# A change to a kernel

A Trainium2 kernel in Tile. Each change is traced through the code before it is run; then its result is given, and at the end why.

## The inputs

From the reference program:

~~~python
D_MODEL = 2048
BATCH = 1
SEQ = 512
DEPTH = 1
CHUNK = 64
D_MIX = D_MODEL
D_LRU = D_MIX // 2
D_POOL = D_MIX - D_LRU
LRU_HEADS = 16
LRU_HEAD_DIM = D_LRU // LRU_HEADS
CONV_WIDTH = 4
LRU_C = 8.0
POOL_WINDOWS = (2, 4, 8, 16)
POOL_GROUPS = len(POOL_WINDOWS)
POOL_GROUP_DIM = D_POOL // POOL_GROUPS
D_FF = ((8 * D_MODEL + 3 * 256 - 1) // (3 * 256)) * 256
N_MOD = 6
EPS = 1e-6
kernel_name = "hybrid_rglru_pool_swiglu_adaln"
_drawn_inputs = setup_inputs
def setup_inputs(seed: int = 0) -> dict:
    key = jax.random.key(seed)
    ks = jax.random.split(key, 24)
    f32 = jnp.float32
    nrm = lambda k, shape, s: jax.random.normal(k, shape, f32) * s
    a0 = jax.random.uniform(ks[12], (DEPTH, D_LRU), f32, 0.9, 0.999)
    s0 = a0 ** (1.0 / LRU_C)
    lam = jnp.log(s0) - jnp.log1p(-s0)
    return {
        "x": nrm(ks[0], (BATCH, SEQ, D_MODEL), 1.0),
        "c": nrm(ks[1], (BATCH, D_MODEL), 1.0),
        "w_ada": nrm(ks[2], (DEPTH, D_MODEL, N_MOD * D_MODEL), 0.5 * D_MODEL ** -0.5),
        "b_ada": nrm(ks[3], (DEPTH, N_MOD * D_MODEL), 0.02),
        "g_norm_mix": 1.0 + nrm(ks[4], (DEPTH, D_MODEL), 0.05),
        "w_in": nrm(ks[5], (DEPTH, D_MODEL, 2 * D_LRU + D_POOL), D_MODEL ** -0.5),
        "w_conv": nrm(ks[6], (DEPTH, CONV_WIDTH, D_LRU), CONV_WIDTH ** -0.5),
        "b_conv": nrm(ks[7], (DEPTH, D_LRU), 0.02),
        "w_rg_a": nrm(ks[8], (DEPTH, LRU_HEADS, LRU_HEAD_DIM, LRU_HEAD_DIM), LRU_HEAD_DIM ** -0.5),
        "b_rg_a": nrm(ks[9], (DEPTH, D_LRU), 0.02),
        "w_rg_i": nrm(ks[10], (DEPTH, LRU_HEADS, LRU_HEAD_DIM, LRU_HEAD_DIM), LRU_HEAD_DIM ** -0.5),
        "b_rg_i": nrm(ks[11], (DEPTH, D_LRU), 0.02),
        "lru_lambda": lam,
        "w_pool": nrm(ks[13], (DEPTH, POOL_GROUPS, POOL_GROUP_DIM, POOL_GROUP_DIM), POOL_GROUP_DIM ** -0.5),
        "ls_pool": 1.0 + nrm(ks[14], (DEPTH, POOL_GROUPS, POOL_GROUP_DIM), 0.1),
        "w_out": nrm(ks[15], (DEPTH, D_MIX, D_MODEL), D_MIX ** -0.5),
        "g_norm_ffn": 1.0 + nrm(ks[16], (DEPTH, D_MODEL), 0.05),
        "w_ffn_gate": nrm(ks[17], (DEPTH, D_MODEL, D_FF), D_MODEL ** -0.5),
        "w_ffn_up": nrm(ks[18], (DEPTH, D_MODEL, D_FF), D_MODEL ** -0.5),
        "w_ffn_down": nrm(ks[19], (DEPTH, D_FF, D_MODEL), D_FF ** -0.5),
        "g_norm_final": 1.0 + nrm(ks[20], (D_MODEL,), 0.05),
    }
def setup_inputs(seed=0):
    import zlib
    import numpy as np
    out = dict(_drawn_inputs(seed))
    spreads = {}
    factors = {'g_norm_mix': 3.609,
     'b_conv': 4.122,
     'b_rg_a': 25.373,
     'b_rg_i': 8.0,
     'ls_pool': 2.951,
     'g_norm_ffn': 3.991}
    for name, (base, spread) in spreads.items():
        noise = np.random.default_rng([zlib.crc32(name.encode()), seed]).standard_normal(out[name].shape)
        drawn = base * np.exp(spread * noise) if base else spread * noise
        out[name] = __import__('jax').numpy.asarray(drawn.astype(out[name].dtype))
    for name, factor in factors.items():
        out[name] = (out[name] * factor).astype(out[name].dtype)
    return out
~~~

## The kernel

This version passes the check below.

~~~python
from collections import deque
from contextlib import ExitStack
import concourse.bass as bass
import concourse.tile as tile
from concourse import mybir
from concourse._compat import with_exitstack
from concourse.masks import make_identity
F32 = mybir.dt.float32
F32R = mybir.dt.float32r
I32 = mybir.dt.int32
AF = mybir.ActivationFunctionType
ALU = mybir.AluOpType
P = 128
D = 2048
T = 512
NT = T // P
KD = D // P
DL = D // 2
NL = DL // P
HD = 64
DFF = 5632
KF = DFF // P
CW = 4
EPS = 1e-6
WINDOWS = (2, 4, 8, 16)
PADW = 16
GELU_C0 = 0.7978845608028654
GELU_C1 = GELU_C0 * 0.044715
ADA_CHUNKS = (1, 1, 2, 2, 2, 2, 2, 2, 2)
GROUP_ENDS = (1, 2, 4, 6, 10, 16)
LOOKAHEAD = 2
RATE_A = 0.5
HELD = 6
EARLY = 0.65
RATE_B = 2.0
RATE_C = 2.6
RATE_D = 1.5
FFN_BLOCKS = (6, 6, 6, 6, 6, 6, 6, 2)
@with_exitstack
def hybrid_trunk(ctx: ExitStack, tc: tile.TileContext, a: dict, out: bass.AP):
    nc = tc.nc
    ctx.enter_context(nc.allow_non_contiguous_dma(reason="parameter rows"))
    const = ctx.enter_context(tc.tile_pool(name="const", bufs=1))
    pool = ctx.enter_context(tc.tile_pool(name="pool", bufs=1))
    psum = ctx.enter_context(tc.tile_pool(name="psum", bufs=1, space=bass.MemoryType.PSUM))
    ctx.enter_context(tc.manual_schedule())
    ids = iter(range(1 << 20))
    def blk(dt=F32):
        return pool.tile([P, PADW + T], dt, tag="blk", bufs=70, name=f"b{next(ids)}")[:, 0:T]
    def padded():
        return pool.tile([P, PADW + T], F32, tag="blk", bufs=70, name=f"b{next(ids)}")
    def stage(tag, bufs, n0, n1, dt=F32):
        t = pool.tile([P, 1024], dt, tag=tag, bufs=bufs, name=f"{tag}{next(ids)}")
        return t[:, 0:n0 * n1].rearrange("p (a b) -> p a b", a=n0)
    def mmps():
        return psum.tile([P, 512], F32, tag="mm", bufs=8, name=f"mm{next(ids)}")
    def load(src, n0, n1):
        t = stage("raw", 6, n0, n1)
        nc.sync.dma_start(out=t, in_=src)
        return t
    def split_into(src, hi, lo):
        nc.scalar.activation(out=hi, in_=src, func=AF.Copy)
        nc.vector.tensor_tensor(out=lo, in0=src, in1=hi.bitcast(F32), op=ALU.subtract)
    def weights(src, n0, n1):
        raw = load(src, n0, n1)
        hi = stage("hi", 4, n0, n1, F32R)
        lo = stage("lo", 4, n0, n1, F32R)
        split_into(raw, hi, lo)
        return hi, lo
    def mm3(ps, l, r, start, stop):
        nc.tensor.matmul(ps, l[0], r[0], start=start, stop=False)
        nc.tensor.matmul(ps, l[0], r[1], start=False, stop=False)
        nc.tensor.matmul(ps, l[1], r[0], start=False, stop=stop)
    def split_new(src):
        hi, lo = blk(F32R), blk(F32R)
        split_into(src, hi, lo)
        return hi, lo
    ident = const.tile([P, P], F32, name="ident")
    make_identity(nc, ident)
    ones = const.tile([P, P], F32, name="ones")
    nc.vector.memset(ones, 1.0)
    ones_r = const.tile([P, P], F32R, name="ones_r")
    nc.vector.tensor_copy(out=ones_r, in_=ones)
    rows_c = const.tile([16, P], F32, name="rows_c")
    nc.scalar.dma_start(out=rows_c, in_=a["c"][0].rearrange("(r p) -> r p", p=P))
    rows_b = const.tile([72, P], F32, name="rows_b")
    nc.gpsimd.dma_start(out=rows_b[0:32, :], in_=a["w_conv"][0].rearrange("i (r p) -> (i r) p", p=P))
    nc.gpsimd.dma_start(out=rows_b[32:40, :], in_=a["b_conv"][0].rearrange("(r p) -> r p", p=P))
    nc.gpsimd.dma_start(out=rows_b[40:48, :], in_=a["b_rg_a"][0].rearrange("(r p) -> r p", p=P))
    nc.gpsimd.dma_start(out=rows_b[48:56, :], in_=a["b_rg_i"][0].rearrange("(r p) -> r p", p=P))
    nc.gpsimd.dma_start(out=rows_b[56:64, :], in_=a["lru_lambda"][0].rearrange("(r p) -> r p", p=P))
    nc.gpsimd.dma_start(out=rows_b[64:72, :], in_=a["ls_pool"][0].rearrange("g (r p) -> (g r) p", p=P))
    rows_a = const.tile([96, P], F32, name="rows_a")
    b_ada = a["b_ada"][0].rearrange("(r p) -> r p", p=P)
    nc.gpsimd.dma_start(out=rows_a[0:32, :], in_=b_ada[0:32, :])
    nc.gpsimd.dma_start(out=rows_a[32:64, :], in_=b_ada[48:80, :])
    nc.gpsimd.dma_start(out=rows_a[64:80, :], in_=a["g_norm_mix"][0].rearrange("(r p) -> r p", p=P))
    nc.gpsimd.dma_start(out=rows_a[80:96, :], in_=a["g_norm_ffn"][0].rearrange("(r p) -> r p", p=P))
    c_act = const.tile([P, KD], F32, name="c_act")
    tp = mmps()
    nc.tensor.transpose(out=tp[:, 0:16], in_=rows_c, identity=ident[0:16, 0:16])
    nc.scalar.activation(out=c_act, in_=tp[:, 0:16], func=AF.Silu)
    cols_a = const.tile([P, 96], F32, name="cols_a")
    cols_b = const.tile([P, 72], F32, name="cols_b")
    def param_columns(rows, cols, n):
        tp = mmps()
        nc.tensor.transpose(out=tp[:, 0:n], in_=rows, identity=ident[0:n, 0:n])
        nc.vector.tensor_copy(out=cols, in_=tp[:, 0:n])
    def rstd_from(ss, n):
        def col(tag):
            return const.tile([P, NT], F32, tag="rs_" + tag, bufs=4, name=f"rs{tag}{next(ids)}")[:, 0:n]
        v, s, r, q, r2 = (col(x) for x in "vsrqo")
        nc.vector.reduce_sum(out=v, in_=ss, axis=mybir.AxisListType.X)
        nc.vector.tensor_scalar(out=v, in0=v, scalar1=1.0 / D, scalar2=EPS, op0=ALU.mult, op1=ALU.add)
        nc.scalar.activation(out=s, in_=v, func=AF.Sqrt)
        nc.vector.reciprocal(out=r, in_=s)
        nc.vector.tensor_tensor(out=q, in0=r, in1=r, op=ALU.mult)
        nc.vector.tensor_tensor(out=q, in0=q, in1=v, op=ALU.mult)
        nc.vector.tensor_scalar(out=q, in0=q, scalar1=-0.5, scalar2=1.5, op0=ALU.mult, op1=ALU.add)
        nc.vector.tensor_tensor(out=r2, in0=q, in1=r, op=ALU.mult)
        return r2
    x2 = a["x"][0]
    xs = [[None] * 4 for _ in range(NT)]
    ss1 = const.tile([P, NT, 4], F32, name="ss1")
    for t in range(NT):
        for q in range(4):
            xt = blk()
            nc.sync.dma_start(out=xt, in_=x2[t * P:(t + 1) * P, q * 512:(q + 1) * 512])
            xs[t][q] = xt
            junk = blk()
            nc.scalar.activation(out=junk, in_=xt, func=AF.Square, accum_out=ss1[:, t, q:q + 1])
    rstd1 = rstd_from(ss1, NT)
    def scale_x(q):
        for t in range(NT):
            nc.vector.tensor_scalar(out=xs[t][q], in0=xs[t][q], scalar1=rstd1[:, t:t + 1], scalar2=None, op0=ALU.mult)
    w_ada = a["w_ada"][0].rearrange("(ko p) (s n) -> p ko s n", p=P, s=6)
    sh = [const.tile([P, KD], F32, name=f"sh{i}") for i in range(2)]
    gs = [const.tile([P, KD], F32, name=f"gs{i}") for i in range(2)]
    def ada_fma(acc, w, k):
        col = c_act[:, k:k + 1]
        acc = acc[k % 2]
        if k < 2:
            nc.vector.tensor_scalar(out=acc, in0=w, scalar1=col, scalar2=None, op0=ALU.mult)
        else:
            nc.vector.scalar_tensor_tensor(out=acc, in0=w, scalar=col, in1=acc, op0=ALU.mult, op1=ALU.add)
    def ada_columns(which, k0, nk, delay=0):
        ncols = nk * P
        acc = [blk()[:, 0:2 * ncols] for _ in range(2)]
        nko = 512 // ncols
        for ko in range(0, KD, nko):
            w = stage("raw", 6, nko, 2 * ncols)
            for i in range(2):
                nc.sync.dma_start(out=w[:, :, i * ncols:(i + 1) * ncols],
                                  in_=w_ada[:, ko:ko + nko, 3 * which + i, k0 * P:k0 * P + ncols])
            for i in range(nko):
                ada_fma(acc, w[:, i, :], ko + i)
            yield
        for _ in range(delay):
            yield
        ps = mmps()
        for j in range(2 * nk):
            for i in range(2):
                nc.tensor.matmul(ps[:, j:j + 1], acc[i][:, j * P:(j + 1) * P], ones[:, 0:1], start=i == 0, stop=i == 1)
        b0 = which * 32
        g = gs[which][:, k0:k0 + nk]
        nc.vector.tensor_tensor(out=g, in0=ps[:, nk:2 * nk], in1=cols_a[:, b0 + 16 + k0:b0 + 16 + k0 + nk], op=ALU.add)
        gn = cols_a[:, 64 + 16 * which + k0:64 + 16 * which + k0 + nk]
        nc.vector.scalar_tensor_tensor(out=g, in0=g, scalar=1.0, in1=gn, op0=ALU.add, op1=ALU.mult)
        nc.vector.tensor_tensor(out=sh[which][:, k0:k0 + nk], in0=ps[:, 0:nk], in1=cols_a[:, b0 + k0:b0 + k0 + nk], op=ALU.add)
    def ada_rows(which, q, dst, delay=0):
        acc, bias = [blk(), blk()], blk()
        col = (which * 3 + 2) * D + q * 512
        nc.sync.dma_start(out=bias, in_=a["b_ada"][:, col:col + 512].broadcast_to([P, 512]))
        for ko in range(0, KD, 2):
            w = load(w_ada[:, ko:ko + 2, 3 * which + 2, q * 512:(q + 1) * 512], 2, 512)
            for i in range(2):
                ada_fma(acc, w[:, i, :], ko + i)
            yield
        nc.gpsimd.tensor_tensor(out=acc[0], in0=acc[0], in1=acc[1], op=ALU.add)
        yield
        hi, lo = split_new(acc[0])
        for _ in range(delay):
            yield
        ps = mmps()
        nc.tensor.matmul(ps, ones_r, hi, start=True, stop=False)
        nc.tensor.matmul(ps, ones_r, lo, start=False, stop=True)
        dst[q] = blk()
        nc.vector.tensor_tensor(out=dst[q], in0=ps, in1=bias, op=ALU.add)
    side = deque()
    credit = [0.0]
    def tick(rate):
        credit[0] += rate
        while credit[0] >= 1.0:
            credit[0] -= 1.0
            while side:
                if next(side[0], side) is not side:
                    break
                side.popleft()
    def finish_side():
        while side:
            for _ in side.popleft():
                pass
        credit[0] = 0.0
    pend = deque()
    deferred = []
    steps_at = {}
    slot_no = [None]
    def at(slot, fn, *args):
        steps_at.setdefault(slot, []).append((fn, args))
    def after(n, fn):
        deferred.append([n, fn])
    def run_next():
        run, w = pend.popleft()
        run(*w)
        for d in list(deferred):
            d[0] -= 1
            if d[0] <= 0:
                deferred.remove(d)
                d[1]()
    def push(src, n0, n1, run, rate=0.0):
        if slot_no[0] is not None:
            for fn, args in steps_at.pop(slot_no[0], []):
                fn(*args)
            slot_no[0] += 1
        tick(rate)
        pend.append((run, weights(src, n0, n1)))
        if len(pend) > LOOKAHEAD:
            run_next()
    def drain():
        while pend:
            run_next()
    w_in = a["w_in"][0].rearrange("(ko p) n -> p ko n", p=P)
    h = [None] * KD
    def make_h(k):
        ps = mmps()
        for t in range(NT):
            nc.tensor.transpose(out=ps[:, t * P:(t + 1) * P], in_=xs[t][k // 4][:, (k % 4) * P:(k % 4 + 1) * P], identity=ident)
        hi, lo, full = blk(F32R), blk(F32R), blk()
        nc.scalar.activation(out=full, in_=ps, func=AF.Identity, scale=gs[0][:, k:k + 1], bias=sh[0][:, k:k + 1])
        split_into(full, hi, lo)
        h[k] = (hi, lo)
    proj = {}
    held = {n: mmps() for n in range(HELD)}
    def held_job(k0, nk, n0, m):
        def run(hi, lo):
            for k in range(nk):
                for j in range(m):
                    mm3(held[n0 + j], (hi[:, k, j * P:(j + 1) * P], lo[:, k, j * P:(j + 1) * P]), h[k0 + k],
                        k0 + k == 0, k0 + k == KD - 1)
            if k0 + nk == KD:
                for n in range(n0, n0 + m):
                    proj[n] = blk()
                    nc.scalar.activation(out=proj[n], in_=held.pop(n), func=AF.Copy)
        return w_in[:, k0:k0 + nk, n0 * P:(n0 + m) * P], nk, m * P, run
    def group_job(k0, nk, n0, m):
        def run(hi, lo):
            for j in range(m):
                n = n0 + j
                ps = mmps()
                for k in range(nk):
                    mm3(ps, (hi[:, k, j * P:(j + 1) * P], lo[:, k, j * P:(j + 1) * P]), h[k0 + k], k == 0, k == nk - 1)
                if k0 == 0:
                    if n < NL:
                        proj[n] = blk()
                    else:
                        pd = padded()
                        nc.gpsimd.memset(pd[:, 0:PADW], 0.0)
                        proj[n] = pd
                    nc.scalar.activation(out=proj[n][:, -T:], in_=ps, func=AF.Copy)
                else:
                    dst = proj[n][:, -T:]
                    nc.vector.tensor_tensor(out=dst, in0=ps, in1=dst, op=ALU.add)
        return w_in[:, k0:k0 + nk, n0 * P:(n0 + m) * P], nk, m * P, run
    def merge(x, y):
        z = sorted([((i + 0.5) / len(x), 0, i) for i in range(len(x))] + [((i + 0.5) / len(y), 1, i) for i in range(len(y))])
        return [(x, y)[w][i] for _, w, i in z]
    starts = [sum(ADA_CHUNKS[:i]) for i in range(len(ADA_CHUNKS))]
    first = ada_columns(0, 0, ADA_CHUNKS[0], 1)
    for _ in range(KD // 4 + 1):
        next(first)
    param_columns(rows_a, cols_a, 96)
    scale_x(0)
    for _ in first:
        pass
    make_h(0)
    param_columns(rows_b, cols_b, 72)
    def project(tiles, done):
        n0, m = tiles[0], len(tiles)
        pss = []
        def run_at(k0):
            def run(hi, lo):
                if k0 == 0:
                    pss.extend(mmps() for _ in tiles)
                for j, ps in enumerate(pss):
                    for k in range(4):
                        mm3(ps, (hi[:, k, j * P:(j + 1) * P], lo[:, k, j * P:(j + 1) * P]), h[k0 + k], k0 + k == 0, k0 + k == KD - 1)
                if k0 + 4 == KD:
                    done(pss)
            return run
        for k0 in range(0, KD, 4):
            push(w_in[:, k0:k0 + 4, n0 * P:(n0 + m) * P], 4, m * P, run_at(k0), RATE_B)
    yt = [None] * KD
    tiny = const.tile([P, 1], F32, name="tiny")
    nc.vector.memset(tiny, 1e-36)
    def lru_conv(j):
        xr = proj.pop(j)
        cv = blk()
        nc.scalar.activation(out=cv, in_=xr, func=AF.Identity, scale=cols_b[:, 24 + j:25 + j], bias=cols_b[:, 32 + j:33 + j])
        for s in (1, 2, 3):
            r = (3 - s) * 8 + j
            nc.vector.scalar_tensor_tensor(out=cv[:, s:], in0=xr[:, 0:T - s], scalar=cols_b[:, r:r + 1], in1=cv[:, s:],
                                           op0=ALU.mult, op1=ALU.add)
        return cv, split_new(cv)
    def lru_gates(j, cv, parts):
        gates = []
        for g in range(2):
            ps = mmps()
            wh, wl = bd[g][j // 4]
            mm3(ps, (wh[:, j % 4, :], wl[:, j % 4, :]), parts, True, True)
            gt = blk()
            nc.scalar.activation(out=gt, in_=ps, func=AF.Sigmoid, bias=cols_b[:, 40 + 8 * g + j:41 + 8 * g + j])
            gates.append(gt)
        nc.gpsimd.tensor_tensor(out=cv, in0=cv, in1=gates[1], op=ALU.mult)
        return gates[0], cv
    def lru_decay(j, r, cv):
        dec = blk()
        nc.scalar.activation(out=dec, in_=r, func=AF.Exp, scale=spn[:, j:j + 1])
        nc.scalar.activation(out=r, in_=r, func=AF.Tanh, scale=sp[:, j:j + 1])
        nc.vector.scalar_tensor_tensor(out=cv, in0=dec, scalar=1.0, in1=cv, op0=ALU.add, op1=ALU.mult)
        return dec, r, cv
    def lru_scan(j, dec, u, cv):
        nc.scalar.activation(out=u, in_=u, func=AF.Sqrt, bias=tiny)
        nc.vector.tensor_tensor(out=cv, in0=cv, in1=u, op=ALU.mult)
        nc.vector.tensor_tensor_scan(out=u, data0=dec, data1=cv, initial=0.0, op0=ALU.mult, op1=ALU.add)
        return u
    def gelu_in(j, ps):
        gr, t1 = blk(), blk()
        nc.scalar.activation(out=gr, in_=ps, func=AF.Copy, scale=0.5)
        nc.scalar.activation(out=t1, in_=ps, func=AF.Square)
        nc.gpsimd.tensor_scalar(out=t1, in0=t1, scalar1=2.0 * GELU_C1, scalar2=2.0 * GELU_C0, op0=ALU.mult, op1=ALU.add)
        nc.gpsimd.tensor_tensor(out=t1, in0=t1, in1=gr, op=ALU.mult)
        return gr, t1
    def lru_out(j, hr, gr, t1):
        nc.scalar.activation(out=t1, in_=t1, func=AF.Tanh)
        nc.gpsimd.tensor_tensor(out=gr, in0=gr, in1=hr, op=ALU.mult)
        nc.vector.scalar_tensor_tensor(out=gr, in0=t1, scalar=1.0, in1=gr, op0=ALU.add, op1=ALU.mult)
        yt[j] = split_new(gr)
    w_pool = a["w_pool"][0]
    inv = const.tile([P, PADW], F32, name="inv")
    for i in range(PADW):
        nc.gpsimd.memset(inv[:, i:i + 1], 1.0 / (i + 1))
    def pool_sums(g, j):
        w = WINDOWS[g]
        cur, sft = proj[16 + 2 * g + j], 1
        while sft < w:
            nxt = padded()
            lo = 2 * sft - 1
            nc.gpsimd.tensor_tensor(out=nxt[:, lo:], in0=cur[:, lo:], in1=cur[:, lo - sft:PADW + T - sft], op=ALU.add)
            cur, sft = nxt, 2 * sft
        return cur
    def pool_mean(g, j, cur):
        w = WINDOWS[g]
        xp = proj.pop(16 + 2 * g + j)
        o = blk()
        nc.vector.scalar_tensor_tensor(out=o, in0=cur[:, PADW:], scalar=1.0 / w, in1=xp[:, PADW:], op0=ALU.mult, op1=ALU.subtract)
        nc.vector.tensor_tensor(out=o[:, 0:w - 1], in0=cur[:, PADW:PADW + w - 1], in1=inv[:, 0:w - 1], op=ALU.mult)
        nc.vector.tensor_tensor(out=o[:, 0:w - 1], in0=o[:, 0:w - 1], in1=xp[:, PADW:PADW + w - 1], op=ALU.subtract)
        return split_new(o)
    def pool_map(g, pooled):
        wh, wl = weights(w_pool[g].rearrange("(ko p) n -> p ko n", p=P), 2, 256)
        for j in range(2):
            ps = mmps()
            for k in range(2):
                mm3(ps, (wh[:, k, j * P:(j + 1) * P], wl[:, k, j * P:(j + 1) * P]), pooled[k], k == 0, k == 1)
            col = cols_b[:, 64 + 2 * g + j:65 + 2 * g + j]
            hi, lo = blk(F32R), blk(F32R)
            nc.scalar.activation(out=hi, in_=ps, func=AF.Copy, scale=col)
            nc.vector.scalar_tensor_tensor(out=lo, in0=ps, scalar=col, in1=hi.bitcast(F32), op0=ALU.mult, op1=ALU.subtract)
            yt[NL + 2 * g + j] = (hi, lo)
    gt1 = [None] * 4
    for q in range(4):
        side.append(ada_rows(0, q, gt1, 2))
    for k0 in range(0, KD, 2):
        side.append(ada_columns(1, k0, 2, 2))
    def small(tag, dt=F32):
        return const.tile([P, NL], dt, tag="sm_" + tag, bufs=1, name=f"sm_{tag}{next(ids)}")
    sp = small("sp")
    lam = cols_b[:, 56:64]
    zc, kk, r, pl, e2 = small("z"), small("k"), small("r"), small("p"), small("e", I32)
    ts, stt, tt = nc.vector.tensor_scalar, nc.vector.scalar_tensor_tensor, nc.vector.tensor_tensor
    stt(out=zc, in0=lam, scalar=-1.0, in1=lam, op0=ALU.mult, op1=ALU.min)
    ts(out=zc, in0=zc, scalar1=-87.0, scalar2=None, op0=ALU.max)
    magic = 12582912.0
    ts(out=kk, in0=zc, scalar1=1.4426950408889634, scalar2=magic, op0=ALU.mult, op1=ALU.add)
    ts(out=kk, in0=kk, scalar1=-magic, scalar2=None, op0=ALU.add)
    stt(out=r, in0=kk, scalar=-0.693359375, in1=zc, op0=ALU.mult, op1=ALU.add)
    stt(out=r, in0=kk, scalar=2.12194440e-4, in1=r, op0=ALU.mult, op1=ALU.add)
    ts(out=pl, in0=r, scalar1=1.0 / 5040, scalar2=None, op0=ALU.mult)
    for cf in (1.0 / 720, 1.0 / 120, 1.0 / 24, 1.0 / 6, 0.5, 1.0):
        stt(out=pl, in0=pl, scalar=cf, in1=r, op0=ALU.add, op1=ALU.mult)
    ts(out=e2, in0=kk, scalar1=127.0, scalar2=8388608.0, op0=ALU.add, op1=ALU.mult)
    y = small("y")
    stt(out=y, in0=pl, scalar=1.0, in1=e2.bitcast(F32), op0=ALU.add, op1=ALU.mult)
    ts(out=r, in0=y, scalar1=2.0, scalar2=None, op0=ALU.add)
    nc.vector.reciprocal(out=r, in_=r)
    tt(out=y, in0=y, in1=r, op=ALU.mult)
    tt(out=r, in0=y, in1=y, op=ALU.mult)
    ts(out=pl, in0=r, scalar1=1.0 / 17, scalar2=None, op0=ALU.mult)
    for n in (15, 13, 11, 9, 7, 5, 3):
        stt(out=pl, in0=pl, scalar=1.0 / n, in1=r, op0=ALU.add, op1=ALU.mult)
    stt(out=pl, in0=pl, scalar=1.0, in1=y, op0=ALU.add, op1=ALU.mult)
    ts(out=zc, in0=lam, scalar1=-1.0, scalar2=0.0, op0=ALU.mult, op1=ALU.max)
    stt(out=sp, in0=pl, scalar=2.0, in1=zc, op0=ALU.mult, op1=ALU.add)
    spn = small("spn")
    ts(out=spn, in0=sp, scalar1=-8.0, scalar2=None, op0=ALU.mult)
    ts(out=sp, in0=sp, scalar1=4.0, scalar2=None, op0=ALU.mult)
    bd = []
    for name in ("w_rg_a", "w_rg_i"):
        raw = stage("raw", 6, NL, P)
        nc.gpsimd.memset(raw, 0.0)
        src = a[name][0].rearrange("(r two) i j -> two i r j", two=2)
        nc.sync.dma_start(out=raw[0:HD, :, 0:HD], in_=src[0])
        nc.sync.dma_start(out=raw[HD:P, :, HD:P], in_=src[1])
        halves = []
        for i in range(2):
            hi, lo = (blk(F32R).rearrange("p (a b) -> p a b", a=4) for _ in range(2))
            split_into(raw[:, 4 * i:4 * i + 4, :], hi, lo)
            halves.append((hi, lo))
        bd.append(halves)
    gstart = 0
    late = []
    for ci, (c0, nk) in enumerate(zip(starts, ADA_CHUNKS)):
        nx = starts[ci + 1] if ci + 1 < len(starts) else None
        if nx is not None:
            side.append(ada_columns(0, nx, ADA_CHUNKS[ci + 1]))
        jobs = []
        n0 = 0
        while n0 < HELD:
            m = min(8 // nk, HELD - n0)
            jobs.append(held_job(c0, nk, n0, m))
            n0 += m
        if c0 + nk in GROUP_ENDS:
            gk = c0 + nk - gstart
            gj = []
            for base, cnt in ((HELD, NL - HELD), (22, 2), (20, 2), (18, 2), (16, 2)):
                n0 = base
                while n0 < base + cnt:
                    m = min(max(1, 8 // gk), base + cnt - n0)
                    gj.append(group_job(gstart, gk, n0, m))
                    n0 += m
            if nx is None:
                late = gj
            else:
                jobs = merge(jobs, gj)
            gstart = c0 + nk
        steps = KD * (ADA_CHUNKS[ci + 1] if nx is not None else 0) / 4
        early = max(1, int(len(jobs) * EARLY))
        for ji, job in enumerate(jobs):
            if ji == early:
                finish_side()
                if nx is not None:
                    for k in range(nx, nx + ADA_CHUNKS[ci + 1]):
                        if k % 4 == 0:
                            scale_x(k // 4)
                        make_h(k)
            push(*job, rate=steps / early if ji < early else 0.0)
        if early >= len(jobs):
            finish_side()
            if nx is not None:
                for k in range(nx, nx + ADA_CHUNKS[ci + 1]):
                    if k % 4 == 0:
                        scale_x(k // 4)
                    make_h(k)
    conv, gate, dec, hr, gl, pm = {}, {}, {}, {}, {}, {}
    def do_conv(j):
        conv[j] = lru_conv(j)
    def do_gates(j):
        gate[j] = lru_gates(j, *conv.pop(j))
    def do_decay(j):
        dec[j] = lru_decay(j, *gate.pop(j))
    def do_scan(j):
        hr[j] = lru_scan(j, *dec.pop(j))
    def do_out(j):
        lru_out(j, hr.pop(j), *gl.pop(j))
    def do_sums(g):
        pm[g] = [pool_sums(g, j) for j in range(2)]
    def do_means(g):
        pm[g] = [pool_mean(g, j, pm[g][j]) for j in range(2)]
    def do_map(g):
        pool_map(g, pm.pop(g))
    def do_gelu(p):
        def done(pss):
            for i in range(2):
                gl[2 * p + i] = gelu_in(2 * p + i, pss[i])
        return done
    for j in range(4):
        at(2 + j, do_conv, j)
        at(4 + j, do_gates, j)
        at(8, do_decay, j)
        at(9 + j // 2, do_scan, j)
        at(10 + j, do_conv, j + 4)
        at(12 + j, do_gates, j + 4)
        at(17, do_decay, j + 4)
        at(18 + j // 2, do_scan, j + 4)
    for j in range(8):
        at((17, 22, 26, 30)[j // 2] + j % 2, do_out, j)
    for i, g in enumerate((3, 2, 1, 0)):
        s0 = (7, 10, 13, 20)[i]
        at(s0, do_sums, g)
        at(s0 + 3, do_means, g)
        at(s0 + 5, do_map, g)
    slot_no[0] = 0
    for job in late:
        push(*job, rate=RATE_A)
    for p in range(4):
        project((8 + 2 * p, 9 + 2 * p), do_gelu(p))
    w_out = a["w_out"][0].rearrange("(ko p) n -> p ko n", p=P)
    korder = [14, 15, 12, 13, 10, 11, 8, 9, 0, 1, 2, 3, 4, 5, 6, 7]
    x1 = [[None] * 4 for _ in range(NT)]
    x1t = [None] * KD
    ss2 = const.tile([P, NT, 4], F32, name="ss2")
    def out_step(q, i, pss, xr):
        def run(hi, lo):
            if i == 0:
                pss.extend(mmps() for _ in range(NT))
            for t in range(NT):
                for k in range(2):
                    yk = yt[korder[i] + k]
                    mm3(pss[t], (yk[0][:, t * P:(t + 1) * P], yk[1][:, t * P:(t + 1) * P]), (hi[:, k, :], lo[:, k, :]),
                        i + k == 0, i + k == KD - 1)
            if i + 2 == KD:
                out_finish(q, pss, xr)
        return run
    def out_finish(q, pss, xr):
        for t in range(NT):
            tmp, o = blk(), xr[t]
            nc.vector.tensor_tensor(out=tmp, in0=pss[t], in1=gt1[q], op=ALU.mult)
            eng = nc.vector if q == 3 else nc.gpsimd
            eng.tensor_tensor(out=o, in0=tmp, in1=o, op=ALU.add)
            x1[t][q] = o
            nc.scalar.activation(out=tmp, in_=o, func=AF.Square, accum_out=ss2[:, t, q:q + 1])
        if q < 3:
            after(2, lambda: x1_transpose(q))
        else:
            x1_transpose(q)
            ffn_input()
    def x1_transpose(q):
        for k in range(4 * q, 4 * q + 4):
            ps = mmps()
            for t in range(NT):
                nc.tensor.transpose(out=ps[:, t * P:(t + 1) * P], in_=x1[t][q][:, (k % 4) * P:(k % 4 + 1) * P], identity=ident)
            x1t[k] = blk()
            nc.scalar.activation(out=x1t[k], in_=ps, func=AF.Copy)
    rbc = []
    h2 = [None] * KD
    def ffn_input():
        rb_ps = mmps()
        rstd2 = rstd_from(ss2, NT)
        for t in range(NT):
            dg = const.tile([P, P], F32, tag="diag", bufs=4, name=f"dg{t}")
            nc.vector.tensor_scalar(out=dg, in0=ident, scalar1=rstd2[:, t:t + 1], scalar2=None, op0=ALU.mult)
            nc.tensor.matmul(rb_ps[:, t * P:(t + 1) * P], ones, dg, start=True, stop=True)
        rbc.append(blk())
        nc.scalar.activation(out=rbc[0], in_=rb_ps, func=AF.Copy)
    def make_h2(k):
        hi, lo = blk(F32R), blk(F32R)
        full = x1t[k]
        nc.vector.scalar_tensor_tensor(out=full, in0=full, scalar=gs[1][:, k:k + 1], in1=rbc[0], op0=ALU.mult, op1=ALU.mult)
        nc.scalar.activation(out=hi, in_=full, func=AF.Identity, bias=sh[1][:, k:k + 1])
        nc.vector.scalar_tensor_tensor(out=lo, in0=full, scalar=sh[1][:, k:k + 1], in1=hi.bitcast(F32), op0=ALU.add, op1=ALU.subtract)
        h2[k] = (hi, lo)
    for q in range(4):
        xr = []
        for t in range(NT):
            xt = blk()
            nc.sync.dma_start(out=xt, in_=x2[t * P:(t + 1) * P, q * 512:(q + 1) * 512])
            xr.append(xt)
        pss = []
        for i in range(0, KD, 2):
            kp = korder[i]
            push(w_out[:, kp:kp + 2, q * 512:(q + 1) * 512], 2, 512, out_step(q, i, pss, xr), RATE_C)
    finish_side()
    wg = a["w_ffn_gate"][0].rearrange("(ko p) n -> p ko n", p=P)
    wu = a["w_ffn_up"][0].rearrange("(ko p) n -> p ko n", p=P)
    wd = a["w_ffn_down"][0].rearrange("(ko p) n -> p ko n", p=P)
    gt2 = [None] * 4
    for q in range(4):
        side.append(ada_rows(1, q, gt2, 2))
    gfin = [None] * 4
    def gate_up(n0, f):
        pss = [[], []]
        def run_at(k0, s):
            def run(hi, lo):
                if k0 == 0:
                    pss[s].extend(mmps() for _ in range(2))
                for k in range(k0, k0 + 4):
                    if h2[k] is None:
                        make_h2(k)
                for j in range(2):
                    for k in range(4):
                        mm3(pss[s][j], (hi[:, k, j * P:(j + 1) * P], lo[:, k, j * P:(j + 1) * P]), h2[k0 + k],
                            k0 + k == 0, k0 + k == KD - 1)
                if k0 + 4 == KD and s == 1:
                    for j in range(2):
                        sg = blk()
                        nc.scalar.activation(out=sg, in_=pss[0][j], func=AF.Silu)
                        nc.vector.tensor_tensor(out=sg, in0=sg, in1=pss[1][j], op=ALU.mult)
                        f.append(split_new(sg))
            return run
        for k0 in range(0, KD, 4):
            for s, wsrc in enumerate((wg, wu)):
                push(wsrc[:, k0:k0 + 4, n0 * P:(n0 + 2) * P], 4, 2 * P, run_at(k0, s), RATE_D)
    def evac(ps, t, q, gate):
        tmp = blk()
        nc.vector.tensor_tensor(out=tmp, in0=ps, in1=gate, op=ALU.mult)
        nc.gpsimd.tensor_tensor(out=x1[t][q], in0=x1[t][q], in1=tmp, op=ALU.add)
    def down(f0, nb, f, q):
        pss = []
        def run_at(i):
            def run(hi, lo):
                if i == 0:
                    pss.extend(mmps() for _ in range(NT))
                for t in range(NT):
                    for k in range(2):
                        fk = f[i + k]
                        mm3(pss[t], (fk[0][:, t * P:(t + 1) * P], fk[1][:, t * P:(t + 1) * P]), (hi[:, k, :], lo[:, k, :]),
                            i + k == 0, i + k == nb - 1)
                if i + 2 == nb:
                    for t in range(NT):
                        evac(pss[t], t, q, gt2[q])
            return run
        for i in range(0, nb, 2):
            push(wd[:, f0 + i:f0 + i + 2, q * 512:(q + 1) * 512], 2, 512, run_at(i))
    f0 = 0
    for bi, nb in enumerate(FFN_BLOCKS):
        f = []
        for n in range(0, nb, 2):
            gate_up(f0 + n, f)
        if bi == 0:
            finish_side()
        if bi < len(FFN_BLOCKS) - 1:
            for q in range(4):
                down(f0, nb, f, q)
        else:
            for q in range(4):
                gfin[q] = blk()
                nc.sync.dma_start(out=gfin[q], in_=a["g_norm_final"][None, q * 512:(q + 1) * 512].broadcast_to([P, 512]))
            ws = []
            for q in range(4):
                ws.append(weights(wd[:, f0:f0 + 2, q * 512:(q + 1) * 512], 2, 512))
                if pend:
                    run_next()
            drain()
            for t in range(NT):
                ss = const.tile([P, 1, 4], F32, tag="ss", bufs=4, name=f"ss3_{t}")
                for q in range(4):
                    ps = mmps()
                    for k in range(2):
                        fk = f[k]
                        mm3(ps, (fk[0][:, t * P:(t + 1) * P], fk[1][:, t * P:(t + 1) * P]), (ws[q][0][:, k, :], ws[q][1][:, k, :]),
                            k == 0, k == 1)
                    tmp = blk()
                    nc.vector.tensor_tensor(out=tmp, in0=ps, in1=gt2[q], op=ALU.mult)
                    nc.vector.tensor_tensor(out=x1[t][q], in0=x1[t][q], in1=tmp, op=ALU.add)
                    nc.scalar.activation(out=tmp, in_=x1[t][q], func=AF.Square, accum_out=ss[:, 0, q:q + 1])
                r = rstd_from(ss, 1)
                for q in range(4):
                    o = x1[t][q]
                    nc.vector.scalar_tensor_tensor(out=o, in0=o, scalar=r, in1=gfin[q], op0=ALU.mult, op1=ALU.mult)
                    nc.sync.dma_start(out=out[t * P:(t + 1) * P, q * 512:(q + 1) * 512], in_=o)
        f0 += nb
_INS = ["x", "c", "w_ada", "b_ada", "g_norm_mix", "w_in", "w_conv", "b_conv", "w_rg_a", "b_rg_a", "w_rg_i", "b_rg_i",
        "lru_lambda", "w_pool", "ls_pool", "w_out", "g_norm_ffn", "w_ffn_gate", "w_ffn_up", "w_ffn_down", "g_norm_final"]
def kernel(**inputs):
    import numpy as _np
    import concourse.bacc as _bacc
    from concourse.bass_utils import run_bass_kernel_spmd as _run
    nc = _bacc.Bacc("TRN2", target_bir_lowering=False, num_devices=1)
    arrays, args = {}, {}
    for name in _INS:
        v = _np.ascontiguousarray(inputs[name])
        arrays[f"in_{name}"] = v
        args[name] = nc.dram_tensor(f"in_{name}", v.shape, mybir.dt.from_np(v.dtype), kind="ExternalInput").ap()
    o = nc.dram_tensor("out_0", (T, D), F32, kind="ExternalOutput").ap()
    with tile.TileContext(nc) as tc:
        hybrid_trunk(tc, args, o)
    r = _run(nc, [arrays], core_ids=[0])
    return r.results[0]["out_0"].reshape(1, T, D)
~~~

## The check

Each version is built for the chip and then run in the instruction-level simulator with its race detector on. The run must end, and the outputs must be finite and agree with the reference within bounds. A version can fail by a data race, a semaphore race, a deadlock, NaN or inf, wrong values, a read of memory that it has not written, or a refusal by the build. The simulator fills memory that was never written with NaN and refuses most reads of bytes that still belong to an earlier tile. Tile gives a tile its slot at its first write; tiles of one tag take their slots in the order in which the code first writes them, while other ready work may be reordered; a deadlock over slots is found when the kernel is built.

## Change 1, to the kernel above

~~~diff
--- before.py
+++ after.py
@@ -29,9 +29,11 @@
 ADA_CHUNKS = (1, 1, 2, 2, 2, 2, 2, 2, 2)
 GROUP_ENDS = (1, 2, 4, 6, 10, 16)
 LOOKAHEAD = 2
+RAW = 6
+BLK = 73
+SPLIT = 3
 RATE_A = 0.5
 HELD = 6
-EARLY = 0.65
 RATE_B = 2.0
 RATE_C = 2.6
 RATE_D = 1.5
@@ -46,16 +48,16 @@
     ctx.enter_context(tc.manual_schedule())
     ids = iter(range(1 << 20))
     def blk(dt=F32):
-        return pool.tile([P, PADW + T], dt, tag="blk", bufs=70, name=f"b{next(ids)}")[:, 0:T]
+        return pool.tile([P, PADW + T], dt, tag="blk", bufs=BLK, name=f"b{next(ids)}")[:, 0:T]
     def padded():
-        return pool.tile([P, PADW + T], F32, tag="blk", bufs=70, name=f"b{next(ids)}")
+        return pool.tile([P, PADW + T], F32, tag="blk", bufs=BLK, name=f"b{next(ids)}")
     def stage(tag, bufs, n0, n1, dt=F32):
         t = pool.tile([P, 1024], dt, tag=tag, bufs=bufs, name=f"{tag}{next(ids)}")
         return t[:, 0:n0 * n1].rearrange("p (a b) -> p a b", a=n0)
     def mmps():
         return psum.tile([P, 512], F32, tag="mm", bufs=8, name=f"mm{next(ids)}")
     def load(src, n0, n1):
-        t = stage("raw", 6, n0, n1)
+        t = stage("raw", RAW, n0, n1)
         nc.sync.dma_start(out=t, in_=src)
         return t
     def split_into(src, hi, lo):
@@ -63,8 +65,8 @@
         nc.vector.tensor_tensor(out=lo, in0=src, in1=hi.bitcast(F32), op=ALU.subtract)
     def weights(src, n0, n1):
         raw = load(src, n0, n1)
-        hi = stage("hi", 4, n0, n1, F32R)
-        lo = stage("lo", 4, n0, n1, F32R)
+        hi = stage("hi", SPLIT, n0, n1, F32R)
+        lo = stage("lo", SPLIT, n0, n1, F32R)
         split_into(raw, hi, lo)
         return hi, lo
     def mm3(ps, l, r, start, stop):
@@ -143,31 +145,36 @@
             nc.vector.tensor_scalar(out=acc, in0=w, scalar1=col, scalar2=None, op0=ALU.mult)
         else:
             nc.vector.scalar_tensor_tensor(out=acc, in0=w, scalar=col, in1=acc, op0=ALU.mult, op1=ALU.add)
-    def ada_columns(which, k0, nk, delay=0):
+    def ada_columns(which, k0, nk, then=None):
         ncols = nk * P
         acc = [blk()[:, 0:2 * ncols] for _ in range(2)]
         nko = 512 // ncols
         for ko in range(0, KD, nko):
-            w = stage("raw", 6, nko, 2 * ncols)
+            w = stage("raw", RAW, nko, 2 * ncols)
             for i in range(2):
                 nc.sync.dma_start(out=w[:, :, i * ncols:(i + 1) * ncols],
                                   in_=w_ada[:, ko:ko + nko, 3 * which + i, k0 * P:k0 * P + ncols])
             for i in range(nko):
                 ada_fma(acc, w[:, i, :], ko + i)
             yield
-        for _ in range(delay):
-            yield
-        ps = mmps()
-        for j in range(2 * nk):
-            for i in range(2):
-                nc.tensor.matmul(ps[:, j:j + 1], acc[i][:, j * P:(j + 1) * P], ones[:, 0:1], start=i == 0, stop=i == 1)
-        b0 = which * 32
-        g = gs[which][:, k0:k0 + nk]
-        nc.vector.tensor_tensor(out=g, in0=ps[:, nk:2 * nk], in1=cols_a[:, b0 + 16 + k0:b0 + 16 + k0 + nk], op=ALU.add)
-        gn = cols_a[:, 64 + 16 * which + k0:64 + 16 * which + k0 + nk]
-        nc.vector.scalar_tensor_tensor(out=g, in0=g, scalar=1.0, in1=gn, op0=ALU.add, op1=ALU.mult)
-        nc.vector.tensor_tensor(out=sh[which][:, k0:k0 + nk], in0=ps[:, 0:nk], in1=cols_a[:, b0 + k0:b0 + k0 + nk], op=ALU.add)
-    def ada_rows(which, q, dst, delay=0):
+        ps = []
+        def reduce():
+            ps.append(mmps())
+            for j in range(2 * nk):
+                for i in range(2):
+                    nc.tensor.matmul(ps[0][:, j:j + 1], acc[i][:, j * P:(j + 1) * P], ones[:, 0:1], start=i == 0, stop=i == 1)
+        def finish():
+            b0 = which * 32
+            g = gs[which][:, k0:k0 + nk]
+            nc.vector.tensor_tensor(out=g, in0=ps[0][:, nk:2 * nk], in1=cols_a[:, b0 + 16 + k0:b0 + 16 + k0 + nk], op=ALU.add)
+            nc.vector.tensor_tensor(out=sh[which][:, k0:k0 + nk], in0=ps[0][:, 0:nk], in1=cols_a[:, b0 + k0:b0 + k0 + nk], op=ALU.add)
+            gn = cols_a[:, 64 + 16 * which + k0:64 + 16 * which + k0 + nk]
+            nc.vector.scalar_tensor_tensor(out=g, in0=g, scalar=1.0, in1=gn, op0=ALU.add, op1=ALU.mult)
+            if then:
+                then()
+        later(1, reduce)
+        later(3, finish)
+    def ada_rows(which, q, dst):
         acc, bias = [blk(), blk()], blk()
         col = (which * 3 + 2) * D + q * 512
         nc.sync.dma_start(out=bias, in_=a["b_ada"][:, col:col + 512].broadcast_to([P, 512]))
@@ -176,30 +183,42 @@
             for i in range(2):
                 ada_fma(acc, w[:, i, :], ko + i)
             yield
+        parts, ps = [], []
+        def reduce():
+            ps.append(mmps())
+            nc.tensor.matmul(ps[0], ones_r, parts[0][0], start=True, stop=False)
+            nc.tensor.matmul(ps[0], ones_r, parts[0][1], start=False, stop=True)
+        def finish():
+            dst[q] = blk()
+            nc.vector.tensor_tensor(out=dst[q], in0=ps[0], in1=bias, op=ALU.add)
         nc.gpsimd.tensor_tensor(out=acc[0], in0=acc[0], in1=acc[1], op=ALU.add)
-        yield
-        hi, lo = split_new(acc[0])
-        for _ in range(delay):
-            yield
-        ps = mmps()
-        nc.tensor.matmul(ps, ones_r, hi, start=True, stop=False)
-        nc.tensor.matmul(ps, ones_r, lo, start=False, stop=True)
-        dst[q] = blk()
-        nc.vector.tensor_tensor(out=dst[q], in0=ps, in1=bias, op=ALU.add)
+        later(2, lambda: parts.append(split_new(acc[0])))
+        later(4, reduce)
+        later(6, finish)
     side = deque()
     credit = [0.0]
+    coming = []
+    def later(n, fn):
+        coming.append([n, fn])
+    def unit():
+        while side:
+            if next(side[0], side) is not side:
+                break
+            side.popleft()
+        due = [c for c in coming if c[0] <= 1]
+        for c in coming:
+            c[0] -= 1
+        coming[:] = [c for c in coming if c[0] > 0]
+        for c in due:
+            c[1]()
     def tick(rate):
         credit[0] += rate
         while credit[0] >= 1.0:
             credit[0] -= 1.0
-            while side:
-                if next(side[0], side) is not side:
-                    break
-                side.popleft()
+            unit()
     def finish_side():
-        while side:
-            for _ in side.popleft():
-                pass
+        while side or coming:
+            unit()
         credit[0] = 0.0
     pend = deque()
     deferred = []
@@ -237,12 +256,26 @@
             nc.tensor.transpose(out=ps[:, t * P:(t + 1) * P], in_=xs[t][k // 4][:, (k % 4) * P:(k % 4 + 1) * P], identity=ident)
         hi, lo, full = blk(F32R), blk(F32R), blk()
         nc.scalar.activation(out=full, in_=ps, func=AF.Identity, scale=gs[0][:, k:k + 1], bias=sh[0][:, k:k + 1])
-        split_into(full, hi, lo)
-        h[k] = (hi, lo)
+        nc.scalar.activation(out=hi, in_=full, func=AF.Copy)
+        def rest():
+            nc.vector.tensor_tensor(out=lo, in0=full, in1=hi.bitcast(F32), op=ALU.subtract)
+            h[k] = (hi, lo)
+        later(2, rest)
+    def make_hs(k0, nk):
+        def go():
+            for k in range(k0, k0 + nk):
+                if k % 4 == 0:
+                    scale_x(k // 4)
+                make_h(k)
+        return go
+    def need_h(k):
+        while h[k] is None:
+            unit()
     proj = {}
     held = {n: mmps() for n in range(HELD)}
     def held_job(k0, nk, n0, m):
         def run(hi, lo):
+            need_h(k0 + nk - 1)
             for k in range(nk):
                 for j in range(m):
                     mm3(held[n0 + j], (hi[:, k, j * P:(j + 1) * P], lo[:, k, j * P:(j + 1) * P]), h[k0 + k],
@@ -267,23 +300,21 @@
                         nc.gpsimd.memset(pd[:, 0:PADW], 0.0)
                         proj[n] = pd
                     nc.scalar.activation(out=proj[n][:, -T:], in_=ps, func=AF.Copy)
+                elif k0 + nk < KD:
+                    dst, tmp = proj[n][:, -T:], blk()
+                    nc.scalar.activation(out=tmp, in_=ps, func=AF.Copy)
+                    nc.gpsimd.tensor_tensor(out=dst, in0=tmp, in1=dst, op=ALU.add)
                 else:
                     dst = proj[n][:, -T:]
                     nc.vector.tensor_tensor(out=dst, in0=ps, in1=dst, op=ALU.add)
         return w_in[:, k0:k0 + nk, n0 * P:(n0 + m) * P], nk, m * P, run
-    def merge(x, y):
-        z = sorted([((i + 0.5) / len(x), 0, i) for i in range(len(x))] + [((i + 0.5) / len(y), 1, i) for i in range(len(y))])
-        return [(x, y)[w][i] for _, w, i in z]
     starts = [sum(ADA_CHUNKS[:i]) for i in range(len(ADA_CHUNKS))]
-    first = ada_columns(0, 0, ADA_CHUNKS[0], 1)
-    for _ in range(KD // 4 + 1):
-        next(first)
+    param_columns(rows_b, cols_b, 72)
+    for c0, nk in zip(starts, ADA_CHUNKS):
+        side.append(ada_columns(0, c0, nk, make_hs(c0, nk)))
+    for _ in range(KD * ADA_CHUNKS[0] // 4):
+        unit()
     param_columns(rows_a, cols_a, 96)
-    scale_x(0)
-    for _ in first:
-        pass
-    make_h(0)
-    param_columns(rows_b, cols_b, 72)
     def project(tiles, done):
         n0, m = tiles[0], len(tiles)
         pss = []
@@ -377,11 +408,6 @@
             nc.scalar.activation(out=hi, in_=ps, func=AF.Copy, scale=col)
             nc.vector.scalar_tensor_tensor(out=lo, in0=ps, scalar=col, in1=hi.bitcast(F32), op0=ALU.mult, op1=ALU.subtract)
             yt[NL + 2 * g + j] = (hi, lo)
-    gt1 = [None] * 4
-    for q in range(4):
-        side.append(ada_rows(0, q, gt1, 2))
-    for k0 in range(0, KD, 2):
-        side.append(ada_columns(1, k0, 2, 2))
     def small(tag, dt=F32):
         return const.tile([P, NL], dt, tag="sm_" + tag, bufs=1, name=f"sm_{tag}{next(ids)}")
     sp = small("sp")
@@ -416,7 +442,7 @@
     ts(out=sp, in0=sp, scalar1=4.0, scalar2=None, op0=ALU.mult)
     bd = []
     for name in ("w_rg_a", "w_rg_i"):
-        raw = stage("raw", 6, NL, P)
+        raw = stage("raw", RAW, NL, P)
         nc.gpsimd.memset(raw, 0.0)
         src = a[name][0].rearrange("(r two) i j -> two i r j", two=2)
         nc.sync.dma_start(out=raw[0:HD, :, 0:HD], in_=src[0])
@@ -428,49 +454,29 @@
             halves.append((hi, lo))
         bd.append(halves)
     gstart = 0
-    late = []
-    for ci, (c0, nk) in enumerate(zip(starts, ADA_CHUNKS)):
-        nx = starts[ci + 1] if ci + 1 < len(starts) else None
-        if nx is not None:
-            side.append(ada_columns(0, nx, ADA_CHUNKS[ci + 1]))
-        jobs = []
+    jobs = []
+    for c0, nk in zip(starts, ADA_CHUNKS):
+        end = c0 + nk
+        new = []
         n0 = 0
         while n0 < HELD:
             m = min(8 // nk, HELD - n0)
-            jobs.append(held_job(c0, nk, n0, m))
+            new.append(held_job(c0, nk, n0, m))
             n0 += m
-        if c0 + nk in GROUP_ENDS:
-            gk = c0 + nk - gstart
-            gj = []
-            for base, cnt in ((HELD, NL - HELD), (22, 2), (20, 2), (18, 2), (16, 2)):
+        if end in GROUP_ENDS:
+            gk = end - gstart
+            for base, cnt in ((HELD, NL - HELD), (22, 2), (20, 2), (18, 2), (16, 2)) if end == KD else ((HELD, NL - HELD), (2 * NL, NL)):
                 n0 = base
                 while n0 < base + cnt:
                     m = min(max(1, 8 // gk), base + cnt - n0)
-                    gj.append(group_job(gstart, gk, n0, m))
+                    new.append(group_job(gstart, gk, n0, m))
                     n0 += m
-            if nx is None:
-                late = gj
-            else:
-                jobs = merge(jobs, gj)
-            gstart = c0 + nk
-        steps = KD * (ADA_CHUNKS[ci + 1] if nx is not None else 0) / 4
-        early = max(1, int(len(jobs) * EARLY))
-        for ji, job in enumerate(jobs):
-            if ji == early:
-                finish_side()
-                if nx is not None:
-                    for k in range(nx, nx + ADA_CHUNKS[ci + 1]):
-                        if k % 4 == 0:
-                            scale_x(k // 4)
-                        make_h(k)
-            push(*job, rate=steps / early if ji < early else 0.0)
-        if early >= len(jobs):
-            finish_side()
-            if nx is not None:
-                for k in range(nx, nx + ADA_CHUNKS[ci + 1]):
-                    if k % 4 == 0:
-                        scale_x(k // 4)
-                    make_h(k)
+            gstart = end
+        jobs.append(new)
+    late = jobs.pop()
+    for ci, new in enumerate(jobs):
+        for job in new:
+            push(*job, rate=KD * ADA_CHUNKS[ci + 1] / 4 / len(new))
     conv, gate, dec, hr, gl, pm = {}, {}, {}, {}, {}, {}
     def do_conv(j):
         conv[j] = lru_conv(j)
@@ -494,28 +500,35 @@
                 gl[2 * p + i] = gelu_in(2 * p + i, pss[i])
         return done
     for j in range(4):
-        at(2 + j, do_conv, j)
-        at(4 + j, do_gates, j)
-        at(8, do_decay, j)
+        at(1 + j, do_conv, j)
+        at(3 + j, do_gates, j)
+        at(7, do_decay, j)
         at(9 + j // 2, do_scan, j)
         at(10 + j, do_conv, j + 4)
         at(12 + j, do_gates, j + 4)
-        at(17, do_decay, j + 4)
-        at(18 + j // 2, do_scan, j + 4)
+        at(17 + 3 * (j // 2), do_decay, j + 4)
+        at(19 + 3 * (j // 2), do_scan, j + 4)
     for j in range(8):
-        at((17, 22, 26, 30)[j // 2] + j % 2, do_out, j)
+        at((16, 22, 26, 30)[j // 2] + j % 2, do_out, j)
     for i, g in enumerate((3, 2, 1, 0)):
-        s0 = (7, 10, 13, 20)[i]
+        s0 = (7, 10, 14, 22)[i]
         at(s0, do_sums, g)
-        at(s0 + 3, do_means, g)
-        at(s0 + 5, do_map, g)
+        at(s0 + 4, do_means, g)
+        at(s0 + 6, do_map, g)
+    gt1 = [None] * 4
+    for q in range(4):
+        side.append(ada_rows(0, q, gt1))
+    for k0 in range(0, KD, 2):
+        side.append(ada_columns(1, k0, 2))
+    for job in late[:2]:
+        push(*job)
     slot_no[0] = 0
-    for job in late:
+    for job in late[2:]:
         push(*job, rate=RATE_A)
     for p in range(4):
         project((8 + 2 * p, 9 + 2 * p), do_gelu(p))
     w_out = a["w_out"][0].rearrange("(ko p) n -> p ko n", p=P)
-    korder = [14, 15, 12, 13, 10, 11, 8, 9, 0, 1, 2, 3, 4, 5, 6, 7]
+    korder = [0, 1, 2, 3, 14, 15, 12, 13, 10, 11, 8, 9, 4, 5, 6, 7]
     x1 = [[None] * 4 for _ in range(NT)]
     x1t = [None] * KD
     ss2 = const.tile([P, NT, 4], F32, name="ss2")
@@ -585,7 +598,7 @@
     wd = a["w_ffn_down"][0].rearrange("(ko p) n -> p ko n", p=P)
     gt2 = [None] * 4
     for q in range(4):
-        side.append(ada_rows(1, q, gt2, 2))
+        side.append(ada_rows(1, q, gt2))
     gfin = [None] * 4
     def gate_up(n0, f):
         pss = [[], []]
~~~

### Trace

1. Hunks in order.
- Constants: `RAW = 6`, `BLK = 73` and `SPLIT = 3` appear; `EARLY` goes.
- `blk`/`padded`: tag "blk" goes from 70 to 73 slots. `load`: "raw" stays at 6. `weights`: tags "hi" and "lo" go from 4 to 3 slots each.
- `ada_columns`/`ada_rows`: the tails become callbacks `reduce`/`finish`, queued by `later`; one "mm" bank stays open between them.
- `unit`, `tick`, `finish_side`: the callbacks run from list `coming`.
- `make_h`: the lo half moves to `rest`; new `make_hs`, `need_h`.
- `group_job`: a middle path through a blk tile and gpsimd. `merge` goes.
- Start-up: nine generators are queued and `param_columns(rows_b...)` moves up.
- Jobs: held first, then group; `late` now also has the held jobs.
- Slots of the `at` table and `korder` change. `gt1` rows are queued later. The second `ada_rows` call loses its delay.

2. Space. A blk tile is 528 * 4 = 2112 bytes, so 73 take 154176 against 147840 before. Raw is 6 * 4096 = 24576 in both. Hi and lo take 6 * 4096 = 24576 against 8 * 4096 = 32768. The sum of `pool` is 203328 against 205184. The const tiles do not change, so the total falls by 1856 bytes and space is no cause of refusal.

3. `unit()` by hand. A generator that ends returns `side`, is popped, and the next one makes its first step in the same unit. `later(1, reduce)` is already in `coming`, so it is due in that unit U. `later(3, finish)` runs at U+2. `coming[:]` is filtered before the callbacks run, so a `later(2, rest)` added inside `finish` is kept and runs at U+4. No callback is lost.

4. Does `finish` read `cols_a` before it is written? Chunk 0 has nko = 4 and four yields. The start-up loop makes `KD * ADA_CHUNKS[0] // 4` = 4 units, so the generator has not ended. `param_columns(rows_a, cols_a, 96)` follows, and `reduce` comes at the fifth unit. The order is right.

5. Is `h[k]` None when used? `held_job` begins with `need_h(k0 + nk - 1)`, and `rest` callbacks run in k order. Group jobs stand behind the held jobs of their chunk: chunk 0 gives 1 held + 2 group, chunk 2 (k 2..3) gives 2 held + 3 group, the last gives 2 held + 10 group. `need_h` ends, since the chunks stand at the front of `side`. `scale_x` comes at k = 0, 4, 8, 12 before the transposes of that quarter. That closes it.

6. PSUM: six held banks leave two. Can two reductions be open at once? A chunk lasts 4 * nk units, at least 4, and the bank is open for 2 units. Rows last 8 units, with `reduce` at U+3 and `finish` at U+5. So one is open at a time, and the other bank serves `make_h` and the group jobs, which write and evacuate one after another. Later, `out_step` opens four banks, the side work one, a transpose one: six of eight.

7. Widths. `group_job` with gk = 1 takes m = 8 from base 16: 1 * 8 * 128 = 1024, which is the stage width. With gk = 4, m = 2 gives 1024; with gk = 6, m = 1 gives 768. They fit. The new path reads PSUM on ScalarE and adds with `nc.gpsimd` from SBUF `tmp` and `dst`, so GpSimd gets no PSUM operand, which the Trainium skill's PSUM page forbids.

8. Are `gt1` and `gs[1]` ready? The chunks end at unit 65 and `need_h(15)` runs on to 69. The late group pushes add 5 units and the projections 32, giving 106. The four row sets end at 97 plus 5, before `out_finish` of q = 0. The columns end near 161, and the w_out pushes add 83. Both are ready.

9. Now the tags with three slots, in the common loop. `push` does `pend.append((run, weights(src, n0, n1)))` with two jobs pending, then `run_next()` because 3 > LOOKAHEAD. Live hi tiles: two pending and the new one, three in all. The previous job's matmuls are already emitted, so its slot comes free. `pool_map` makes a third tile with two pending and uses it at once, before the push makes its own. Three slots just suffice here.

10. Does any other place hold more than three? The last FFN block has
`ws.append(weights(wd[:, f0:f0 + 2, ...], 2, 512))` with `if pend: run_next()`.
At entry `pend` holds two jobs, from the last `gate_up`.
- q = 0: two pending plus ws[0] makes three; one job runs, leaving two live.
- q = 1: one pending, ws[0], ws[1] makes three; the other job runs, leaving ws[0], ws[1].
- q = 2: ws[0..2] makes three; `pend` is empty and nothing runs.
- q = 3: the fourth hi tile must be written, while ws[0], ws[1], ws[2] hold all three slots.

11. Can one of those be released first? Their only readers are the `mm3` calls in `for t in range(NT)`, which stands after all four `weights` calls and after `drain()`. The t = 0 round itself reads `ws[3]`, and ws[0] is read again at t = 1, 2 and 3. So the last reader of ws[0] on TensorE comes behind a matmul that needs ws[3], and ws[3]'s hi needs the slot of ws[0], ws[1] or ws[2]. That is a closed cycle; no order of other ready work opens it, because PSUM and data order keep it. The same holds for "lo". The old count of 4 was exactly this live set.

12. Could `RAW` or `BLK` break sooner? Raw tiles are consumed by the splits or FMAs emitted with them, apart from nothing long-lived. The blk count at the peak cannot hide the cycle above, and a lack there would be the same class. The `korder` change begins with yt 0..3: `do_out` for these is at slots 16, 17, 22, 23. The late and project pushes cover slots 0..25, and the out pushes begin at 26, so they exist. Tiles 6 and 7 come at slots 30 and 31; their out step is i = 14, run near slot 42. `pool_map` for g = 0 is at slot 28 and gives yt 8 and 9; korder puts them at i = 10, pushed at slot 36. All are written before use.

13. Weighing. The scheduling rewrite of the side work closes on every point traced. The certain fault is the cut of "hi"/"lo" to three slots against four `ws` entries that live together. It arises at slot allocation, before any simulation, so it precedes any numerical or race question. The forecast is a deadlock over slots reported while the kernel is built.

Verdict before the run: it deadlocks (chance of passing: 3 in 100).

### Result

The version deadlocked.

~~~text
DeadlockException: Deadlock detected!
Tile hi2351_13967 (needed by I-13969, InstActivation from kernel.py::64) is waiting for a slot of tag 'hi' of pool 'pool' (bufs=3); all of that tag's slots are held by hi2336_13887, hi2339_13917, hi2348_13961.
If the tiles on a line above must be live at the same time, raise bufs= for their tag or give some of them another tag.
  line 698, in kernel: with tile.TileContext(nc) as tc:
~~~

## Trying a fix

Steps 10 and 11 hold: `hi2351` is the hi half of `ws[3]`, and the holders `hi2336`, `hi2339` and `hi2348` belong to `ws[0]`, `ws[1]` and `ws[2]`, filling `bufs=3`. `SPLIT = 3` set it off. Four slots with `BLK = 73` would need 211520 bytes, so the fourth pair should borrow idle "raw" slots.

~~~diff
--- before.py
+++ after.py
@@ -64,8 +64,8 @@
         nc.scalar.activation(out=hi, in_=src, func=AF.Copy)
         nc.vector.tensor_tensor(out=lo, in0=src, in1=hi.bitcast(F32), op=ALU.subtract)
-    def weights(src, n0, n1):
+    def weights(src, n0, n1, th="hi", tl="lo", bufs=SPLIT):
         raw = load(src, n0, n1)
-        hi = stage("hi", SPLIT, n0, n1, F32R)
-        lo = stage("lo", SPLIT, n0, n1, F32R)
+        hi = stage(th, bufs, n0, n1, F32R)
+        lo = stage(tl, bufs, n0, n1, F32R)
         split_into(raw, hi, lo)
         return hi, lo
@@ -661,5 +661,6 @@
             ws = []
             for q in range(4):
-                ws.append(weights(wd[:, f0:f0 + 2, q * 512:(q + 1) * 512], 2, 512))
+                tags = ("raw", "raw", RAW) if q == 3 else ("hi", "lo", SPLIT)
+                ws.append(weights(wd[:, f0:f0 + 2, q * 512:(q + 1) * 512], 2, 512, *tags))
                 if pend:
                     run_next()
~~~

The "hi" and "lo" tags now hold three live `ws` halves each. The fourth load uses three "raw" slots of six: source, hi and lo. Earlier raw tiles are freed by their splits, and no raw tile follows. Sizes match at 4096 bytes, and `pool` stays at 203328. The remaining risk is a race or wrong value in the rewritten side work, which the build stop hid; the traced order of callbacks and slots speaks against it. Chance of passing: 88 in 100.

The patched version passed the check.

The run confirms the forecast: the slot cycle is gone, and the check found no second fault in the side work that the build stop had hidden; the patched version was not run on a chip. The patch cures the fault. It keeps three "hi" and three "lo" slots, `RAW` and `BLK`, and adds no wait of its own beyond slot reuse in "raw". No other printed place needs the mend.

## Why change 1 failed

A tile takes its slot at its first write, and the slot comes free only after the last use of the tile that holds it. That a tile takes its slot at its first write comes from the stated check. Before the change, four slots for each of `hi` and `lo` covered the four `ws` entries, once the pending jobs had run, so no first write had to wait for a reader behind it.

On a chip. The build stops while the instructions are being ordered, so no program exists and nothing reaches a chip.

The trace in hindsight. The forecast of the trace was right. Steps 10 and 11 decided it. Step 10 holds. Step 11 holds except for "Their only readers are the `mm3` calls": each hi tile is also read by the subtraction in `split_into` that makes its lo half. That read comes before the matmuls, so the last reader and the cycle are as the step says.

Step 8 lets the row sets end at unit 97, as if their first step fell in unit 65. They are queued only after the earlier pushes and `need_h` have already run that unit, so they start and end one or two units later. Their `finish` still comes before `out_finish` of q = 0.

Step 12 has two false slot numbers. "run near slot 42": out pushes begin at slot 26, so i = 14 is pushed at slot 33 and runs at 35. "pushed at slot 36": i = 10 is pushed at slot 31 and runs at 33. Its conclusion survives, since tile 7 is emitted at slot 31 and the g = 0 map at 28.

Step 12 also passed over the "blk" peak without a count. The patched version leaves `BLK` at 73 and passes, which settles that doubt for the check, together with the callback order and the new `korder`.

To carry over. When a change lowers the slot count of a tag, count the live tiles at every place that collects several before using one, here the `ws` list after its pending jobs are run, and not only in the steady push loop.
